# A change to a kernel

A Trainium2 kernel in raw Bass. Each change is traced through the code before it is run; then its result is given, and at the end why.

## The inputs

From the reference program:

~~~python
D_MODEL = 1024
BATCH = 1
SEQ = 256
DEPTH = 2
HEAD_DIM = 64
GLA_HEADS = 4
GLA_WIDTH = GLA_HEADS * HEAD_DIM
GLA_GATE_RANK = 16
GLA_TAU = 16.0
GLA_CHUNK = 64
RWKV_HEADS = 4
RWKV_WIDTH = RWKV_HEADS * HEAD_DIM
RWKV_DECAY_RANK = 64
RWKV_ICLR_RANK = 64
RWKV_VRES_RANK = 32
RWKV_GATE_RANK = 160
RWKV_GN_EPS = 64e-5
NSA_HEADS = 8
NSA_KV_HEADS = 2
NSA_WIDTH = NSA_HEADS * HEAD_DIM
NSA_KV_WIDTH = NSA_KV_HEADS * HEAD_DIM
NSA_CMP_BLOCK = 32
NSA_CMP_STRIDE = 16
NSA_CMP_HIDDEN = 256
NSA_SEL_BLOCK = 64
NSA_N_SELECT = 16
NSA_WINDOW = 512
NSA_SEL_QCHUNK = 32
NSA_WIN_QBLOCK = 128
ROPE_THETA = 10000.0
FFN_HIDDEN = ((8 * D_MODEL + 3 * 256 - 1) // (3 * 256)) * 256
DEEPNORM_ALPHA = (2 * DEPTH) ** 0.25
DEEPNORM_BETA = (8 * DEPTH) ** -0.25
LN_EPS = 1e-5
MASK_NEG = -1e30
GLA_COLS = (GLA_WIDTH, GLA_WIDTH, GLA_WIDTH, GLA_WIDTH, GLA_GATE_RANK)
RWKV_COLS = (RWKV_WIDTH, RWKV_WIDTH, RWKV_WIDTH,
             RWKV_DECAY_RANK, RWKV_ICLR_RANK, RWKV_GATE_RANK)
def setup_inputs(seed=0):
    out = dict(first_inputs(seed))
    for name, value in second_inputs(seed + 1).items():
        if name != "x":
            out[name + "_2"] = value
    return out
def setup_inputs(seed=0):
    import zlib
    import numpy as np
    out = dict(_drawn_inputs(seed))
    spreads = {}
    factors = {'gla_b_a': 3.488,
     'gla_ln_w': 3.44,
     'gla_ln_b': 5.336,
     'rwkv_w2': 3.671,
     'rwkv_a0': 4.145,
     'rwkv_v0': 4.907,
     'rwkv_k_k': 3.708,
     'rwkv_k_a': 3.529,
     'rwkv_ln_w': 2.919,
     'rwkv_ln_b': 4.886,
     'nsa_pos_k': 38.733,
     'nsa_pos_v': 8.0,
     'b_rg_a_2': 24.587,
     'b_rg_x_2': 6.806,
     'sinks_2': 6.31,
     'b_router_2': 3.296,
     'b_gu_2': 8.0,
     'b_down_2': 8.0}
    for name, (base, spread) in spreads.items():
        noise = np.random.default_rng([zlib.crc32(name.encode()), seed]).standard_normal(out[name].shape)
        drawn = base * np.exp(spread * noise) if base else spread * noise
        out[name] = jnp.asarray(drawn.astype(out[name].dtype))
    for name, factor in factors.items():
        out[name] = (out[name] * factor).astype(out[name].dtype)
    return out
~~~

## The kernel

This version passes the check below. Parts that the changes do not touch are left out, as marked.

~~~python
from contextlib import ExitStack
import numpy as np
import concourse.bass as bass
from concourse import mybir
F32 = mybir.dt.float32
I32 = mybir.dt.int32
ALU = mybir.AluOpType
ACT = mybir.ActivationFunctionType
AX = mybir.AxisListType
P = 128
T = 256
NT = T // P
D = 1024
KT = D // P
DEPTH = 2
HD = 64
# ... lines 17 to 26 left out
NE, TOPK = 32, 4
DE = 1024
SLOTS_E = 64
NITEM = NE + T * TOPK // SLOTS_E
MIN_ITEM = T * TOPK // SLOTS_E
LIMIT, SWIGLU_ALPHA = 7.0, 1.702
LRU_C = 8.0
GELU_C, GELU_K = 0.7978845608028654, 0.044715
SLOT = 4096
RING = 4
ADA = 12 // DEPTH
S_IN, S_ADA, S_CMP, S_WO, S_GU, S_DN = 0, 7, 7 + ADA, 9 + ADA, 11 + ADA, 22 + ADA
LAYER_SLOTS = 28 + ADA
# ... lines 40 to 43 left out
N_SLOTS = S_MOE + ITEM_SLOTS * NE
# ... lines 45 to 60 left out
CONST_FIELDS, CONST_COLS = layout([
    ("ident", P), ("diag_add", P), ("prev_add", P), ("pairs", 4 * P), ("levels", 7 * P), ("ones", T),
    ("head_ones", P), ("rot", P), ("cos", T), ("sin", T), ("iota", P), ("cmp_add", 30), ("cmp_any", 2), ("fold", 1), ("part", 1), ("eps", 1)])
def constants():
# ... lines 65 to 79 left out
    half = HD // 2
# ... lines 81 to 103 left out
def program(nc, dram):
    ctx = ExitStack()
    with ctx:
# ... lines 107 to 109 left out
        def S(name):
            if name not in sems:
                sems[name] = ctx.enter_context(nc.semaphore(name))
            return sems[name]
        ring = sb("ring", [P, RING, SLOT])
        X = sb("X", [P, NT, D])
        XT = sb("XT", [P, KT, T])
        OT = XT
        HT = sb("HT", [P, NF, T])
        TOK = sb("TOK", [P, NT, 512])
        NV = sb("NV", [P, NT, 280])
        CST = sb("CST", [P, CONST_COLS])
# ... lines 122 to 125 left out
        SB = sb("SB", [P, 14272])
        SM = sb("SM", [P, 176])
        COND = sb("COND", [P, KT + 6 * KT])
        ps = ctx.enter_context(nc.psum_tensor("ps", [P, 8, 512], F32))
        ITI = SA[:, 5056:5056 + 8 + NITEM].bitcast(I32)
        def cst(name):
            a, b = CONST_FIELDS[name]
            return CST[:, a:b]
# ... lines 134 to 138 left out
        def view(region, at, shape):
            n = int(np.prod(shape))
            v = region[:, at:at + n]
            if len(shape) == 2:
                v = v.rearrange("p (a b) -> p a b", a=shape[0])
            elif len(shape) == 3:
                v = v.rearrange("p (a b c) -> p a b c", a=shape[0], b=shape[1])
            elif len(shape) == 4:
                v = v.rearrange("p (a b c d) -> p a b c d", a=shape[0], b=shape[1], c=shape[2])
            return v
        def bank(b, n=1):
            return ps[:, b:b + n, :].rearrange("p a n -> p (a n)")
        ident = cst("ident")
# ... lines 152 to 156 left out
        def need_slot(eng, i):
            eng.wait_ge(arrived[i % RING], 16 * (i // RING + 1))
# ... lines 159 to 175 left out
        def link(eng, name):
            n = [0]
            def step(ins):
                n[0] += 1
                ins.then_inc(S(name), 1)
            def joined(ins):
                step(ins)
                eng.wait_ge(S(name), n[0])
            return step, joined
        def stream(sp, i):
            if i >= RING:
                name, value = released(i - RING)
                sp.wait_ge(S(name), value)
            sp.dma_start(slot(i), dram["stream"][i]).then_inc(arrived[i % RING], 16)
        def layer_params(sp, l):
# ... lines 191 to 193 left out
            sp.dma_start(PAR[:, 0:LAYER_COLS], dram["layer"][l]).then_inc(S("par_loaded"), 16)
            sp.dma_start(HN[:].rearrange("p a b -> p (a b)"),
                         dram["head_norm"][l:l + 1, :].broadcast_to([P, 1024])).then_inc(S("par_loaded"), 16)
        def norm_params(sp, n):
            if n % 2:
                sp.wait_ge(S("x_ready"), n)
            else:
                sp.wait_ge(S("mix_ready"), n + 1)
# ... lines 202 to 213 stand in the diff
                        norm_params(sp, 2 * l)
                    if s == S_GU + 8:
                        norm_params(sp, 2 * l + 1)
                        if l + 1 < DEPTH:
                            layer_params(sp, l + 1)
                        else:
                            for n in range(2):
                                sp.dma_start(GAINS[:, n, :], dram["gains"][n:n + 1, :].broadcast_to([P, D])).then_inc(S("gain_loaded"), 16)
        def turned_bank(n):
            return (0, 4, 0, 4, 0, 1)[n]
        def transpose_x_pe(pe, n, src, ready):
            b0 = turned_bank(n)
            for t in range(NT):
                pe.wait_ge(S(ready[t][0]), ready[t][1])
                for b in range(4):
                    for k in range(2):
                        m = pe.transpose(ps[:, b0 + b, (k * NT + t) * P:(k * NT + t + 1) * P],
                                         src[:, t, (2 * b + k) * P:(2 * b + k + 1) * P], ident)
                    if t == NT - 1:
                        m.then_inc(S("xt_ps"), 1)
# ... lines 234 to 274 left out
        def project_act(act, l, groups):
            for g in groups:
                act.wait_ge(S("proj_ready"), 15 * l + g + 1)
                if g < 10:
                    to, n = HT[:, 2 * g:2 * g + 2, :].rearrange("p a t -> p (a t)"), 512
                elif g == 10:
                    to, n = HT[:, 20, :], T
                elif g < 13:
                    to, n = NV[:, g - 11, :], 280
                else:
                    to, n = TOK[:, g - 13, :], 512
                nc.scalar.activation(to, ps[:, proj_bank(g), 0:n], ACT.Copy,
                                     scale=HD ** -0.5 if g == 0 else 1.0).then_inc(S("proj_evac"), 1)
        def mix_dve(v, l, I, L):
            v.wait_ge(S("proj_evac"), 15 * l + 7)
            v.wait_ge(S("par_loaded"), 32 * (l + 1))
            HX = HT[:, T_R:T_MISC + 1, :]
            MD = view(SB, 0, [9, T])
            I(nc.vector.tensor_tensor(MD[:, :, 1:T], HX[:, :, 0:T - 1], HX[:, :, 1:T], ALU.subtract))
            L(nc.vector.tensor_scalar(MD[:, :, 0:1], HX[:, :, 0:1], -1.0, None, ALU.mult))
            for j in range(9):
                ins = nc.vector.scalar_tensor_tensor(out=HX[:, j, :], in0=MD[:, j, :], scalar=par("mu")[:, j:j + 1],
# ... lines 297 to 299 left out
            ins.then_inc(S("mixed"), 1)
            v.wait_ge(S("mixed"), l + 1)
        def head_norm_dve(v, I, L, src, eps, which, n, XC, SQ2):
            s8, v8, d8, r8 = (SM[:, 8 * i:8 * i + 8] for i in range(4))
            X8 = XC.rearrange("p (a b) -> p a b", b=HD)
            L(nc.vector.tensor_reduce(s8, src, AX.X, ALU.add))
            L(nc.vector.tensor_scalar(s8, s8, 1.0 / HD, None, ALU.mult))
            L(nc.vector.tensor_tensor(X8, src, s8.unsqueeze(2).broadcast_to([P, 8, HD]), ALU.subtract))
            L(nc.vector.tensor_tensor(SQ2, XC, XC, ALU.mult))
            L(nc.vector.tensor_reduce(v8, SQ2.rearrange("p (a b) -> p a b", b=HD), AX.X, ALU.add))
# ... lines 310 to 312 left out
            L(nc.vector.tensor_tensor(X8, X8, r8.unsqueeze(2).broadcast_to([P, 8, HD]), ALU.mult))
            X2 = XC.rearrange("p (t c) -> p t c", t=NT)
            v.wait_ge(S("par_loaded"), 32 * (n // 2 + 1))
            L(nc.vector.tensor_tensor(X2, X2, HN[:, which:which + 1, :].broadcast_to([P, NT, 256]), ALU.mult))
            L(nc.vector.tensor_tensor(X2, X2, HN[:, which + 1:which + 2, :].broadcast_to([P, NT, 256]), ALU.add))
        def head_norm_act(act, n):
            act.wait_ge(S("head_var"), n + 1)
            nc.scalar.activation(SM[:, 16:24], SM[:, 8:16], ACT.Sqrt).then_inc(S("head_std"), 1)
        G_LB, G_T0, G_T1 = view(SA, 0, [2, T]), view(SA, 512, [2, T]), view(SA, 1024, [2, T])
        G_EK = [view(SA, 1536 + 512 * i, [2, T]) for i in range(2)]
# ... lines 323 to 328 stand in the diff
                              HT[M_GA:M_GA + 16, T_MISC, :], start=True, stop=True)
            m.then_inc(S("gla_z"), 1)
# ... lines 331 to 359 left out
        def gla_decay_act(act, l, L):
# ... lines 361 to 363 left out
            nc.scalar.activation(G_T0, G_T0, ACT.Ln, bias=cst("ones")[:, 0:1]).then_inc(S("gla_lp"), 1)
# ... lines 365 to 374 left out
        def gla_decay_dve(v, l, I, L):
            v.wait_ge(S("gla_z"), l + 1)
            for c in range(2):
                ins = nc.vector.tensor_scalar(G_T1[:, c, :], ps[:, 4, c * T:(c + 1) * T], par("b_a")[:, c:c + 1], None, ALU.add)
                if c == 0:
                    I(ins)
            ins.then_inc(S("gla_zb"), 1)
# ... lines 382 to 385 left out
                (I if c == 0 else L)(nc.vector.tensor_tensor_scan(G_LB[:, c, :], cst("ones"), G_T1[:, c, :], 0.0,
                                                                  ALU.mult, ALU.add))
# ... lines 388 to 459 left out
        def rwkv_gates_act(act, l, I):
            act.wait_ge(S("rw_z"), l + 1)
            for b, to, bias in ((6, LW, "w0"), (7, AA, "a0")) + (((4, SV, "v0"),) if l else ()):
                for c in range(2):
                    ins = nc.scalar.activation(to[:, c, :], ps[:, b, c * T:(c + 1) * T], ACT.Sigmoid,
                                               bias=par(bias)[:, c:c + 1])
                    I(ins)
            nc.scalar.activation(GT, ps[:, 5, :].rearrange("p (t c) -> p t c", t=NT), ACT.Copy).then_inc(S("rw_gates"), 1)
# ... lines 468 to 488 left out
                    L(nc.vector.tensor_tensor_scan(LC[:, c, j * P:(j + 1) * P], cst("ones")[:, 0:P],
                                                   LW[:, c, j * P:(j + 1) * P], 0.0, ALU.mult, ALU.add))
# ... lines 491 to 527 left out
        def rwkv_values_act(act, l):
            act.wait_ge(S("rw_vt_ps"), l + 1)
            nc.scalar.activation(VT, ps[:, 7, :].rearrange("p (t c) -> p t c", t=NT), ACT.Copy).then_inc(S("rw_vt"), 1)
# ... lines 531 to 552 left out
        def rwkv_bk_act(act, l):
            act.wait_ge(S("rw_bk_ps"), l + 1)
            nc.scalar.activation(BK, ps[:, 7, :].rearrange("p (t c) -> p t c", t=2), ACT.Copy).then_inc(S("rw_bk"), 1)
        def rwkv_init_dve(v, l, I, L):
# ... lines 557 to 563 stand in the diff
            nc.vector.tensor_copy(TT, idb).then_inc(S("rw_init"), 1)
        def rwkv_mask_dve(v, l, u):
            v.wait_ge(S("rw_pairs"), 8 * l + u + 1)
            nc.vector.tensor_tensor(MM[:, u, :, :].rearrange("p a s -> p (a s)"), ps[:, 5 + u % 2, :], cst("pairs"),
                                    ALU.mult).then_inc(S("rw_mm"), 1)
        def inverse_level_dve(v, l, s):
            n, us = s // 2, slice(4 * (s % 2), 4 * (s % 2) + 4)
            if s >= 2:
                v.wait_ge(S("rw_z_ps"), 14 * l + s - 1)
            lev = cst("levels")[:, n * P:(n + 1) * P].unsqueeze(1).broadcast_to([P, 4, P])
            nc.vector.tensor_tensor(MK[:, us, :], MM[:, us, 0, :], lev, ALU.mult).then_inc(S("rw_mk"), 1)
        def inverse_update_dve(v, l, s):
            us = slice(4 * (s % 2), 4 * (s % 2) + 4)
# ... lines 577 to 608 left out
        def inverse_product_act(act, l, s):
# ... lines 610 to 613 left out
            nc.scalar.activation(ZM[:, g:g + 4, :].rearrange("p u s -> p (u s)"), ps[:, 5, :], ACT.Copy).then_inc(S("rw_zc"), 1)
# ... lines 615 to 633 left out
        def chunk_out_pe(pe, l, j):
# ... lines 635 to 643 left out
            for c in range(2):
# ... lines 645 to 647 left out
                for h in range(2 * c, 2 * c + 2):
                    to = ps[:, 7, (4 * j + h) * HD:(4 * j + h + 1) * HD]
                    pe.matmul(to, MM[:, 4 * j + h, 1, :], US[:, h * HD:(h + 1) * HD], start=j == 0, stop=False,
                              skip_group_check=True)
                    m = pe.matmul(to, MM[:, 4 * j + h, 3, :], VT[:, j, h * HD:(h + 1) * HD], start=False, stop=True,
                                  skip_group_check=True)
# ... lines 654 to 664 left out
        def chunk_state_dve(v, l, I):
            v.wait_ge(S("rw_s_ps"), l + 1)
            for h in range(4):
                c, rows = h // 2, slice(HD * (h % 2), HD * (h % 2) + HD)
                ins = nc.vector.tensor_scalar(S0[rows, c, h % 2, :], ps[rows, 5, c * HD:(c + 1) * HD],
# ... lines 670 to 672 left out
            ins.then_inc(S("rw_s"), 1)
# ... lines 674 to 709 left out
        def cmp_pool(pool, l):
# ... lines 711 to 716 left out
            for i, (tile, emb) in enumerate(((T_KC, "pos_k"), (T_VC, "pos_v"))):
                for g in range(2):
                    rows = slice(HD * g, HD * (g + 1))
                    src = HT[rows, tile, :].rearrange("p (c j w) -> p w j c", j=8, w=2)
                    pos = par(emb)[rows, :].rearrange("p (j w) -> p w j", w=2)
                    for w in range(2):
                        for half in range(2):
                            ins = nc.gpsimd.tensor_tensor(
# ... lines 725 to 727 left out
                            ins.then_inc(S("cmp_blocks"), 1)
# ... lines 729 to 784 left out
        NU = len(FIRST_UNITS)
# ... lines 786 to 792 left out
        def attention_keys(kind, g):
            rows = slice(HD * g, HD * (g + 1))
# ... lines 795 to 803 left out
        def attention_scores_pe(pe, n):
# ... lines 805 to 807 left out
            rows = slice(HD * g, HD * (g + 1))
# ... lines 809 to 846 left out
        def attention_out_act(act, n):
            kind, t, g = UNITS[n]
            kw = min(width(kind, t), P)
            for k in range(key_tiles(n)):
# ... lines 851 to 854 left out
                nc.scalar.activation(N_PT[0:kw, x % 4, :], ps[0:kw, turn_bank(n, k), :], ACT.Copy).then_inc(S("att_pt"), 1)
# ... lines 856 to 883 left out
        def attention_scale_dve(v, n, L):
# ... lines 885 to 897 left out
            nc.vector.tensor_tensor(to, to, rg.unsqueeze(2).broadcast_to([P, 4, w]), ALU.mult).then_inc(S("att_p"), 1)
        def attention_merge_dve(v, n, I):
            v.wait_ge(S("att_pv"), tiles_before(n))
            for t in range(NT):
                ins = nc.vector.tensor_copy(OT[:, 4 if n <= NU * DEPTH else 0:8 if n <= NU * DEPTH else 4, t * P:(t + 1) * P],
# ... lines 903 to 905 left out
            ins.then_inc(S("nsa_out"), 1)
# ... lines 907 to 918 left out
        def layer_norm_dve(v, n, b0, ready, L, tiles=range(NT)):
            for t in tiles:
# ... lines 921 to 933 left out
                nc.vector.tensor_tensor(X[:, t, :], X[:, t, :], LNB, ALU.add).then_inc(S("x_tile" if t == 0 else "x_ready"), 1)
                v.wait_ge(S("x_tile" if t == 0 else "x_ready"), n + 1)
        def layer_norm_act(act, n, tiles=range(NT)):
            for t in tiles:
                s, q, r = SM[:, 80 + t:81 + t], SM[:, 84 + t:85 + t], SM[:, 88 + t:89 + t]
                act.wait_ge(S("ln_mean"), 2 * n + t + 1)
                nc.scalar.activation(SQ, X[:, t, :], ACT.Square, bias=s, accum_out=q).then_inc(S("ln_sq"), 1)
# ... lines 941 to 999 left out
        def second_sp(sp):
            for done in ("gla_out", "rw_out", "nsa_out"):
                sp.wait_ge(S(done), DEPTH)
            sp.dma_start(PAR[:, 0:SECOND_COLS], dram["second"]).then_inc(S("par2_loaded"), 16)
            sp.dma_start(SM[:, 128:168], dram["small"].broadcast_to([P, 40])).then_inc(S("par2_loaded"), 16)
# ... lines 1005 to 1007 left out
            sp.dma_start(LNW, dram["gains"][2:3, :].broadcast_to([P, D])).then_inc(S("gain_loaded"), 16)
# ... lines 1009 to 1012 left out
        def modulation_pe(pe, l, i):
            n = ADA * l + i
            if i < ADA:
                need_slot(pe, l * LAYER_SLOTS + S_ADA + i)
                w = slot(l * LAYER_SLOTS + S_ADA + i).rearrange("p (k n) -> p k n", k=KT)
            if i:
                pe.wait_ge(S("mod_part"), n)
                for b in range(4):
                    m = pe.matmul(ps[:, 0, 384 + 4 * i - 4 + b:385 + 4 * i - 4 + b], PART[:, b * P:(b + 1) * P], cst("fold"),
# ... lines 1022 to 1029 left out
        def modulation_act(act, l, i):
            n = ADA * l + i
            act.wait_ge(S("mod_ready"), n + 1)
            if n:
                act.wait_ge(S("mod_sum"), n)
# ... lines 1035 to 1041 stand in the diff
            v.wait_ge(S("mod"), DEPTH)
            if m >= 2:
                v.wait_ge(S("mod_ps"), m - 1)
            nc.vector.tensor_tensor(DG[m % 2], ident.unsqueeze(1).broadcast_to([P, KT, P]),
                                    MODC[:, KT * m:KT * (m + 1)].unsqueeze(2).broadcast_to([P, KT, P]),
                                    ALU.mult).then_inc(S("mod_diag"), 1)
        def spread_pe(pe, m):
# ... lines 1049 to 1051 left out
            for c in range(2):
                x = pe.matmul(ps[:, 4 + 2 * (m % 2) + c, :], cst("ones")[:, 0:P],
                              DG[m % 2][:, 4 * c:4 * c + 4, :].rearrange("p k n -> p (k n)"), start=True, stop=True)
            x.then_inc(S("mod_ps"), 1)
        def spread_act(act, m):
            act.wait_ge(S("mod_ps"), m + 1)
            nc.scalar.activation(MOD[:, m, :], bank(4 + 2 * (m % 2), 2), ACT.Copy).then_inc(S("mod_rows"), 1)
        def rms_act(act, n, t, ready):
# ... lines 1060 to 1062 left out
            nc.scalar.activation(SQ2, X[:, t, :], ACT.Square, accum_out=SM[:, 92 + t:93 + t]).then_inc(S("rms_sq"), 1)
            act.wait_ge(S("rms_var"), 2 * n + t + 1)
            nc.scalar.activation(SM[:, 96 + t:97 + t], SM[:, 94 + t:95 + t], ACT.Sqrt).then_inc(S("rms_std"), 1)
# ... lines 1066 to 1102 left out
        def project2_act(act, groups):
            for g in groups:
# ... lines 1105 to 1111 left out
                nc.scalar.activation(to, src, ACT.Copy).then_inc(S("proj2_evac"), 1)
        LSL = SM[:, 100:104]
        def lam_act(act, L):
            lam = par2("lam")
            act.wait_ge(S("par2_loaded"), 32)
            L(nc.scalar.activation(SM[:, 104:108], lam, ACT.Abs))
            L(nc.scalar.activation(SM[:, 104:108], SM[:, 104:108], ACT.Exp, scale=-1.0))
            nc.scalar.activation(SM[:, 104:108], SM[:, 104:108], ACT.Ln, bias=cst("ones")[:, 0:1]).then_inc(S("lru_act"), 1)
# ... lines 1120 to 1141 left out
        def lru_dve(v, I, L):
# ... lines 1143 to 1148 left out
            for d in range(1, 4):
                for c in range(4):
                    ins = nc.vector.scalar_tensor_tensor(out=XC2[:, c, d:T], in0=xr[:, c, 0:T - d],
# ... lines 1152 to 1157 left out
            ins.then_inc(S("lru_dve"), 1)
# ... lines 1159 to 1163 left out
            for c in range(4):
                ins = nc.vector.tensor_scalar(RA[:, c, :], RA[:, c, :], LSL[:, c:c + 1], None, ALU.mult)
                if c < 3:
                    I(ins)
            ins.then_inc(S("lru_dve"), 1)
# ... lines 1169 to 1196 left out
        def merge_root_act(act, a):
            ks, b = branch(a)
            act.wait_ge(S("merge_ss"), a + 1)
            nc.scalar.activation(ROWS[:, a, :], ps[:, b, 0:T], ACT.Sqrt, scale=1.0 / 512, bias=cst("eps")).then_inc(S("merge_rms"), 1)
        def merge_scale_dve(v, a, I, L):
# ... lines 1202 to 1205 left out
            for k in ks:
                ins = nc.vector.scalar_tensor_tensor(out=OT[:, k, :], in0=OT[:, k, :], scalar=gain[:, k % 4:k % 4 + 1],
# ... lines 1208 to 1210 left out
            ins.then_inc(S("merge_scaled"), 1)
# ... lines 1212 to 1227 left out
        def residual_dve(v, t, I, L):
            v.wait_ge(S("mix2_ready"), t + 1)
            if t == NT - 1:
                v.sem_inc(S("moe_slot"), RING)
# ... lines 1232 to 1234 left out
            nc.vector.tensor_tensor(X[:, t, :], X[:, t, :], YT, ALU.add).then_inc(S("x_tile" if t == 0 else "x_ready"), 1)
            v.wait_ge(S("x_tile" if t == 0 else "x_ready"), 2 * DEPTH + 1)
# ... lines 1237 to 1245 left out
        OH, OX, OW = (view(SB, 12288 + NITEM * i, [NITEM])[0:NE, :] for i in range(3))
        RNKT = view(SB, 12544, [T])
        GTT = view(SA, 4800, [T])
        def router_pe(pe):
            pe.wait_ge(S("xt_ready"), 4 * 6)
            pe.wait_ge(S("x_ready"), 2 * DEPTH + 1)
# ... lines 1252 to 1258 left out
            strict, ones = cst("pairs")[:, 0:P], cst("ones")[:, 0:P]
            pe.matmul(ps[:, 1, 0:NE], strict, SEL[:, 0, :], start=True, stop=True)
            pe.matmul(ps[:, 1, NE:2 * NE], strict, SEL[:, 1, :], start=True, stop=False)
            pe.matmul(ps[:, 1, NE:2 * NE], ones, SEL[:, 0, :], start=False, stop=True)
            for t in range(NT):
                m = pe.matmul(ps[0:NE, 1, 2 * NE:2 * NE + 1], SEL[:, t, :], ones[:, 0:1], start=t == 0, stop=t == NT - 1)
            m.then_inc(S("counts"), 1)
            pe.wait_ge(S("nxt"), 1)
            pe.matmul(ps[0:NE, 0, P:P + 1], cst("pairs")[0:NE, P:P + NE], NXT, start=True, stop=True).then_inc(S("item_end"), 1)
            for t in range(NT):
                m = pe.transpose(ps[0:NE, 2, t * P:(t + 1) * P], RNK[:, t, :], ident)
            m.then_inc(S("rank_t_ps"), 1)
            pe.wait_ge(S("gates"), 1)
            for t in range(NT):
                m = pe.transpose(ps[0:NE, 1, t * P:(t + 1) * P], GT2[:, t, :], ident)
            m.then_inc(S("gates_t_ps"), 1)
            pe.wait_ge(S("owner"), 1)
            pe.matmul(ps[0:1, 0, 256:256 + NITEM], cst("part")[0:NE, :], OH, start=True, stop=True)
            m = pe.matmul(ps[0:1, 0, 384:384 + NITEM], ones[0:NE, 0:1], OH, start=True, stop=True)
            m.then_inc(S("owner_ps"), 1)
            pe.wait_ge(S("gates_t"), 1)
            for t in range(NT):
                pe.matmul(ps[:, 3, t * NITEM:(t + 1) * NITEM], RNKT[0:NE, t * P:(t + 1) * P], OH, start=True, stop=False)
                pe.matmul(ps[:, 3, t * NITEM:(t + 1) * NITEM], ones[0:NE, :], OW, start=False, stop=True)
# ... lines 1283 to 1289 stand in the diff
                                  start=True, stop=True)
        def router_act(act):
            act.wait_ge(S("top"), 1)
            for t in range(NT):
                nc.scalar.activation(GT2[:, t, :], LG[:, t, :], ACT.Exp, bias=NEGM[:, t:t + 1]).then_inc(S("gate_exp"), 1)
        def router_dve(v, I, L):
            v.wait_ge(S("counts"), 1)
            L(nc.vector.tensor_tensor(LG, ps[:, 0, 0:2 * NE].rearrange("p (t e) -> p t e", t=NT),
                                      BR.unsqueeze(1).broadcast_to([P, NT, NE]), ALU.add))
# ... lines 1299 to 1301 left out
            fourth = M8[:, :, TOPK - 1:TOPK].broadcast_to([P, NT, NE])
            I(nc.vector.tensor_tensor(EQ, LG, fourth, ALU.is_equal))
            L(nc.vector.tensor_tensor(SEL, LG, fourth, ALU.is_gt))
            L(nc.vector.tensor_reduce(REM, SEL, AX.X, ALU.add))
            for t in range(NT):
                I(nc.vector.tensor_tensor_scan(CUM[:, t, :], cst("ones")[:, 0:NE], EQ[:, t, :], 0.0, ALU.mult, ALU.add))
            L(nc.vector.tensor_scalar(REM, REM, -1.0, float(TOPK), ALU.mult, ALU.add))
            L(nc.vector.tensor_tensor(CUM, CUM, REM.unsqueeze(2).broadcast_to([P, NT, NE]), ALU.is_le))
# ... lines 1310 to 1317 left out
            nc.vector.tensor_reduce(NXT, OVER, AX.X, ALU.add).then_inc(S("nxt"), 1)
# ... lines 1319 to 1323 left out
            nc.vector.tensor_tensor(GT2, GT2, RSUM.unsqueeze(2).broadcast_to([P, NT, NE]), ALU.mult).then_inc(S("gates"), 1)
# ... lines 1325 to 1330 left out
            L(nc.vector.scalar_tensor_tensor(out=OH, in0=OX, scalar=0.0, in1=OH, op0=ALU.is_ge, op1=ALU.mult))
            nc.vector.scalar_tensor_tensor(out=OW, in0=OX, scalar=-float(SLOTS_E), in1=OH, op0=ALU.mult,
# ... lines 1333 to 1338 left out
            L(nc.vector.tensor_reduce(SM[0:1, 108:109], valid, AX.X, ALU.add))
            nc.vector.tensor_copy(ITI[0:1, 0:1], SM[0:1, 108:109]).then_inc(S("items"), 1)
# ... lines 1341 to 1346 left out
        hid = HT[:].rearrange("p a t -> p (a t)")
        XE = view(hid, 0, [KT, P])
        EH, EHT, EY = view(hid, 1024, [512]), view(hid, 1536, [4, P]), view(hid, 2048, [512])
        EPT = view(hid, 2560, [T])
# ... lines 1351 to 1357 stand in the diff
            return eng.value_load(ITI[0:1, 0:1], min_val=MIN_ITEM // 2, max_val=NITEM // 2)
# ... lines 1359 to 1364 stand in the diff
                    for b in range(ITEM_SLOTS):
                        k = q * ITEM_SLOTS + b
# ... lines 1367 to 1378 stand in the diff
        def moe_pe(pe):
            with pe.Fori(0, moe_pairs(pe)) as it:
                for q in range(2):
                    if q == 0:
                        pe.wait_ge(S("moe_p"), it + 1)
                        pe.wait_ge(S("moe_y_evac"), it * 2 + 1)
                        for k in range(KT):
                            for t in range(NT):
                                m = pe.matmul(ps[:, 2 + k // 4, (k % 4) * P:(k % 4 + 1) * P], HF[:, t, k * P:(k + 1) * P],
                                              EP0[:, t, :, :].rearrange("p a s -> p (a s)"), start=t == 0, stop=t == NT - 1)
# ... lines 1389 to 1394 stand in the diff
                        for k in range(2):
                            for a in range(2):
# ... lines 1397 to 1413 stand in the diff
                        for k in range(4):
                            for c in range(2):
# ... lines 1416 to 1432 stand in the diff
                    if q == 0:
                        act.wait_ge(S("moe_xe_ps"), it + 1)
                        for g in range(2):
                            nc.scalar.activation(XE[:, 4 * g:4 * g + 4, :].rearrange("p k s -> p (k s)"), ps[:, 2 + g, :],
# ... lines 1437 to 1452 stand in the diff
            with v.Fori(0, pairs) as it:
                for q in range(2):
                    for t in range(NT):
                        nc.vector.tensor_scalar(EPW[:, q, t, :, :], both, RANK[:, t, bass.ds(it * 2 + q, 1)],
                                                GATE[:, t, bass.ds(it * 2 + q, 1)], ALU.is_equal, ALU.mult)
# ... lines 1458 to 1482 stand in the diff
            v.wait_ge(S("moe_done"), 1)
            for t in range(NT):
                L(nc.vector.tensor_tensor(YT, bank(4 + 2 * t, 2), MOD[:, 5, :], ALU.mult))
                nc.vector.tensor_tensor(X[:, t, :], X[:, t, :], YT, ALU.add).then_inc(S("x_tile" if t == 0 else "x_ready"), 1)
                v.wait_ge(S("x_tile" if t == 0 else "x_ready"), 2 * DEPTH + 2)
            v.wait_ge(S("gain_loaded"), 48)
            for t in range(NT):
                rms_dve(v, 2, t, L)
                nc.vector.scalar_tensor_tensor(out=X[:, t, :], in0=X[:, t, :], scalar=SM[:, 98 + t:99 + t], in1=LNW,
# ... lines 1492 to 1615 left out
        def _(sp):
# ... lines 1617 to 1620 left out
            sp.dma_start(dram["out"].rearrange("(t p) d -> p t d", p=P), X[:]).then_inc(S("stored"), 16)
            sp.wait_ge(S("stored"), 16)
        @block.gpsimd
        def _(pool):
            for l in range(DEPTH):
# ... lines 1626 to 1634 stand in the diff
                project_pe(pe, l, (5,))
                rwkv_norm_pe(pe, l)
                project_pe(pe, l, (6,))
# ... lines 1638 to 1640 left out
                transpose_x_pe(pe, 2 * l + 1, X, (("x_tile", 2 * l + 1), ("x_ready", 2 * l + 1)))
# ... lines 1642 to 1658 left out
            transpose_x_pe(pe, 5, HF, (("h_tile", 2), ("h_ready", 2)))
            router_pe(pe)
            moe_pe(pe)
# ... lines 1662 to 1668 stand in the diff
                rwkv_ranks_act(act, l, I)
                project_act(act, l, (9,))
                gla_decay_act(act, l, L)
                rwkv_gates_act(act, l, I)
                project_act(act, l, (10,))
                gla_query_act(act, l)
                project_act(act, l, (11, 12))
                rwkv_decay_act(act, l, I)
                rwkv_values_act(act, l)
                project_act(act, l, (13, 14))
# ... lines 1679 to 1681 left out
                for t in range(NT):
                    layer_norm_act(act, 2 * l + 1, (t,))
                    if l == DEPTH - 1:
                        rms_act(act, 0, t, (("x_tile", "x_ready")[t], 2 * DEPTH))
# ... lines 1686 to 1701 left out
            for t in range(NT):
                rms_act(act, 1, t, (("x_tile", "x_ready")[t], 2 * DEPTH + 1))
            router_act(act)
            moe_act(act)
            for t in range(NT):
                rms_act(act, 2, t, (("x_tile", "x_ready")[t], 2 * DEPTH + 2))
# ... lines 1708 to 1714 stand in the diff
                rwkv_square_dve(v, l, I, L)
                gla_decay_dve(v, l, I, L)
# ... lines 1717 to 1723 stand in the diff
                for t in range(NT):
                    layer_norm_dve(v, 2 * l + 1, 4, ("down_ready", 7 * l + 6), L, (t,))
                    if l == DEPTH - 1:
                        modulated_dve(v, 0, t, L)
            v.wait_ge(S("par2_loaded"), 32)
# ... lines 1729 to 1750 left out
def lay_out(a):
# ... lines 1752 to 1755 left out
    stream = np.zeros((N_SLOTS, P, SLOT), f)
    layer = np.zeros((DEPTH, P, LAYER_COLS), f)
    head_norm = np.zeros((DEPTH, 4 * 256), f)
    def put(to, fields, name, value, rows=slice(0, P), at=0):
        x = fields[name][0] + at
        to[rows, x:x + value.shape[1]] = value
    for l in range(DEPTH):
# ... lines 1763 to 1776 left out
        rows = np.concatenate([np.arange(512), 512 + qperm])
# ... lines 1778 to 1811 left out
    rows = np.concatenate([qperm, 512 + np.arange(512)])
    stream[S_WO2:S_MOE] = slots_of(a["w_out_2"][0][rows], 512)
    moe = stream[S_MOE:].reshape(NE, ITEM_SLOTS, P, SLOT)
    moe[:, 0:4] = a["w_gu_2"][0].reshape(NE, 4, 2, P, 2 * DE).transpose(0, 1, 3, 2, 4).reshape(NE, 4, P, SLOT)
    moe[:, 4:6] = a["w_down_2"][0].reshape(NE, 2, 4, P, D).transpose(0, 1, 3, 2, 4).reshape(NE, 2, P, SLOT)
    second = np.zeros((P, SECOND_COLS), f)
    F2 = SECOND_FIELDS
    put(second, F2, "conv_w", a["conv_w_2"][0].reshape(4, 4, P).transpose(2, 1, 0).reshape(P, 16))
    put(second, F2, "conv_b", channels(a["conv_b_2"][0]))
    for field, name in (("rg_a", "w_rg_a_2"), ("rg_x", "w_rg_x_2")):
        for c in range(4):
            for h in range(2):
                put(second, F2, field, a[name][0][2 * c + h], slice(HD * h, HD * (h + 1)), c * P + h * HD)
# ... lines 1825 to 1829 left out
    put(second, F2, "router", a["w_router_2"][0].reshape(KT, P, NE).transpose(1, 0, 2).reshape(P, KT * NE))
    return {
        "x": a["x"][0], "stream": stream, "layer": layer, "head_norm": head_norm, "second": second,
        "ln": np.stack([a[n][l] for l in range(DEPTH) for n in ("ln1_w", "ln1_b", "ln2_w", "ln2_b")]),
# ... lines 1834 to 1840 stand in the diff
    import concourse.bacc as bacc
    from concourse.bass_utils import run_bass_kernel_spmd
    nc = bacc.Bacc("TRN2", target_bir_lowering=False, num_devices=1)
    arrays = {f"in_{k}": np.ascontiguousarray(v) for k, v in lay_out(inputs).items()}
    dram = {k[3:]: nc.dram_tensor(k, v.shape, F32, kind="ExternalInput").ap() for k, v in arrays.items()}
    dram["out"] = nc.dram_tensor("out_0", (T, D), F32, kind="ExternalOutput").ap()
    program(nc, dram)
    r = run_bass_kernel_spmd(nc, [arrays], core_ids=[0])
    return r.results[0]["out_0"].reshape(1, T, D)
~~~

## The check

Each version is built for the chip and then run in the instruction-level simulator with its race detector on. The run must end, and the outputs must be finite and agree with the reference within bounds. A version can fail by a data race, a semaphore race, a deadlock, NaN or inf, wrong values, a read of memory that it has not written, or a refusal by the build. The simulator fills memory that was never written with NaN and refuses most reads of bytes that still belong to an earlier tile.

## Change 1, to the kernel above

~~~diff
--- before.py
+++ after.py
@@ -202,12 +202,16 @@
             sp.dma_start(LNW, dram["ln"][2 * n:2 * n + 1, :].broadcast_to([P, D])).then_inc(S("ln_loaded"), 16)
             sp.dma_start(LNB, dram["ln"][2 * n + 1:2 * n + 2, :].broadcast_to([P, D])).then_inc(S("ln_loaded"), 16)
         def first_sp(sp):
-            sp.dma_start(X[:], dram["x"].rearrange("(t p) d -> p t d", p=P)).then_inc(S("start_loaded"), 16)
-            sp.dma_start(CST[:], dram["const"]).then_inc(S("start_loaded"), 16)
+            sp.dma_start(X[:], dram["x"].rearrange("(t p) d -> p t d", p=P)).then_inc(S("x_loaded"), 16)
+            sp.dma_start(CST[:, 0:P], dram["const"][:, 0:P]).then_inc(S("x_loaded"), 16)
+            stream(sp, 0)
+            need_slot(sp, 0)
+            sp.dma_start(CST[:, P:CONST_COLS], dram["const"][:, P:CONST_COLS]).then_inc(S("start_loaded"), 16)
             sp.dma_start(COND[:], dram["cond"]).then_inc(S("start_loaded"), 16)
             for l in range(DEPTH):
                 for s in range(LAYER_SLOTS):
-                    stream(sp, l * LAYER_SLOTS + s)
+                    if l + s:
+                        stream(sp, l * LAYER_SLOTS + s)
                     if l == 0 and s == 1:
                         layer_params(sp, 0)
                     if s == S_WO + RING:
@@ -323,6 +327,8 @@
         G_KH = [view(SA, 2560 + 512 * i, [2, T]) for i in range(2)]
         G_ST = view(SA, 3584, [4, 384])
         def gla_gate_pe(pe, l):
+            if l == 0:
+                pe.wait_ge(S("start_loaded"), 32)
             pe.wait_ge(S("mixed"), l + 1)
             for c in range(2):
                 m = pe.matmul(ps[:, 4, c * T:(c + 1) * T], par("misc")[M_GA:M_GA + 16, c * P:(c + 1) * P],
@@ -557,7 +563,7 @@
             v.wait_ge(S("rw_bonus"), l + 1)
             I(nc.vector.memset(S0, 0.0))
             L(nc.vector.tensor_copy(SM[:, 32:40], ps[:, 4, 0:8]))
-            v.wait_ge(S("start_loaded"), 48)
+            v.wait_ge(S("start_loaded"), 32)
             L(nc.vector.tensor_copy(CR, COND[:, 0:KT].unsqueeze(2).broadcast_to([P, KT, 32])))
             idb = ident.unsqueeze(1).broadcast_to([P, 8, P])
             I(nc.vector.tensor_copy(TM, idb))
@@ -1035,7 +1041,7 @@
             nc.scalar.activation(PART, ps[:, 4, :], ACT.Copy).then_inc(S("mod_part"), 1)
         def modulation_dve(v, l):
             v.wait_ge(S("mod_sum"), ADA * (l + 1))
-            v.wait_ge(S("start_loaded"), 48)
+            v.wait_ge(S("start_loaded"), 32)
             to = MODC[:, 4 * ADA * l:4 * ADA * (l + 1)]
             nc.vector.tensor_tensor(to, to, ps[:, 0, 384:384 + 4 * ADA], ALU.add).then_inc(S("mod"), 1)
         def spread_dve(v, m):
@@ -1283,7 +1289,7 @@
             for t in range(NT, 2 * NT):
                 m = pe.matmul(ps[:, 3, t * NITEM:(t + 1) * NITEM], GTT[0:NE, (t - NT) * P:(t - NT + 1) * P], OH, start=True, stop=True)
             m.then_inc(S("places_ps"), 1)
-            pe.wait_ge(S("par2_loaded"), 48)
+            pe.wait_ge(S("par2_loaded"), 64)
             for t in range(NT):
                 for c in range(2):
                     pe.matmul(ps[:, 4 + 2 * t + c, :], GTT[0:NE, t * P:(t + 1) * P], BD[0:NE, c * 512:(c + 1) * 512],
@@ -1351,7 +1357,8 @@
         EG, EU, ES = (view(hid, 2816 + 512 * i, [512]) for i in range(3))
         EP0 = view(hid, 4352, [NT, 2, SLOTS_E])
         EPW = view(hid, 4608, [2, NT, 2, SLOTS_E])
-        BG = [view(SB, 10240 + 1024 * q, [2, 512]) for q in range(2)]
+        BGU = view(SB, 10240, [2, 2, 512])
+        EOW = view(hid, 5120, [2, SLOTS_E])
         PAIR_SLOTS = 2 * ITEM_SLOTS
         def moe_pairs(eng):
             eng.wait_ge(S("items"), 1)
@@ -1359,6 +1366,7 @@
         def moe_sp(sp):
             sp.wait_ge(S("h_ready"), 2)
             sp.dma_start(BD[0:NE, :], dram["b_down"]).then_inc(S("par2_loaded"), 16)
+            sp.dma_start(BGU[0:NE, :, :, :].rearrange("p h a n -> p (h a n)"), dram["b_gu"]).then_inc(S("par2_loaded"), 16)
             with sp.Fori(0, moe_pairs(sp)) as it:
                 for q in range(2):
                     e = sp.value_load(ITI[0:1, bass.ds(it * 2 + 8 + q, 1)], min_val=0, max_val=NE - 1)
@@ -1367,12 +1375,6 @@
                         sp.wait_ge(S("moe_slot"), it * PAIR_SLOTS + k + 1)
                         sp.dma_start(slot(S_MOE + k), dram["stream"][bass.ds(e * ITEM_SLOTS + S_MOE + b, 1), :, :]
                                      .rearrange("a p n -> (a p) n")).then_inc(arrived[(S_MOE + k) % RING], 16)
-                        if b == 0:
-                            sp.wait_ge(S("moe_bias_used"), it * 2 + q + 1)
-                            for half in range(2):
-                                sp.dma_start(BG[q][HD * half:HD * (half + 1), :, :].rearrange("p a n -> p (a n)"),
-                                             dram["b_gu"][bass.ds(e * 2 + half, 1), :].broadcast_to([SLOTS_E, 1024])
-                                             ).then_inc(S("moe_bias"), 16)
         def need_moe_slot(pe, it, k):
             i = S_MOE + k
             pe.wait_ge(arrived[i % RING], it * (16 * PAIR_SLOTS // RING) + 16 * (i // RING + 1))
@@ -1389,6 +1391,10 @@
                         m.then_inc(S("moe_xe_ps"), 1)
                         pe.wait_ge(S("moe_xe"), it * 2 + 2)
                     pe.wait_ge(S("moe_gu_evac"), it * 2 + q + 1)
+                    for a in range(2):
+                        for half in range(2):
+                            pe.matmul(ps[HD * half:HD * (half + 1), a, :], EOW[0:NE, q, :], BGU[0:NE, half, a, :],
+                                      start=True, stop=False, skip_group_check=True)
                     for b in range(4):
                         need_moe_slot(pe, it, q * ITEM_SLOTS + b)
                         w = slot(S_MOE + q * ITEM_SLOTS + b).rearrange("p (k a h n) -> p k a h n", k=2, a=2, h=2)
@@ -1397,17 +1403,20 @@
                                 for half in range(2):
                                     m = pe.matmul(ps[HD * half:HD * (half + 1), a, :],
                                                   XE[:, 2 * b + k, q * SLOTS_E:(q + 1) * SLOTS_E], w[:, k, a, half, :],
-                                                  start=b + k == 0, stop=b + k == 4, skip_group_check=True)
+                                                  start=False, stop=b + k == 4, skip_group_check=True)
                         m.then_inc(S("moe_slot"), 1)
+                    pe.wait_ge(S("moe_pt"), it * 2 + q + 1)
+                    pe.wait_ge(S("moe_y_evac"), it * 2 + q + 1)
+                    moe_return_pe(pe)
+                    for t in range(NT):
+                        m = pe.transpose(ps[:, 3, t * P:(t + 1) * P], EPW[:, q, t, :, :].rearrange("p h s -> p (h s)"), ident)
+                    m.then_inc(S("moe_pt_ps"), 1)
                     pe.wait_ge(S("moe_h"), it * 2 + q + 1)
                     for f in range(4):
                         m = pe.transpose(ps[:, 2, f * P:(f + 1) * P], EH[:, f * P:(f + 1) * P], ident)
                     m.then_inc(S("moe_ht_ps"), 1)
+                    pe.wait_ge(S("moe_pt"), it * 2 + q + 2)
                     pe.wait_ge(S("moe_ht"), it * 2 + q + 1)
-                    for t in range(NT):
-                        m = pe.transpose(ps[:, 2, t * P:(t + 1) * P], EPW[:, q, t, :, :].rearrange("p h s -> p (h s)"), ident)
-                    m.then_inc(S("moe_pt_ps"), 1)
-                    pe.wait_ge(S("moe_y_evac"), it * 2 + q + 1)
                     for b in range(2):
                         need_moe_slot(pe, it, q * ITEM_SLOTS + 4 + b)
                         w = slot(S_MOE + q * ITEM_SLOTS + 4 + b).rearrange("p (k c n) -> p k c n", k=4, c=2)
@@ -1416,17 +1425,16 @@
                                 m = pe.matmul(ps[HD * c:HD * (c + 1), 3, :], EHT[:, k, HD * b:HD * (b + 1)], w[:, k, c, :],
                                               start=b + k == 0, stop=b + k == 4, skip_group_check=True)
                         m.then_inc(S("moe_slot"), 1)
-                    pe.wait_ge(S("moe_pt"), it * 2 + q + 1)
-                    pe.wait_ge(S("moe_y_evac"), it * 2 + q + 2)
-                    for t in range(NT):
-                        for c in range(2):
-                            rows = slice(HD * c, HD * (c + 1))
-                            m = pe.matmul(ps[:, 4 + 2 * t + c, :], EPT[rows, t * P:(t + 1) * P], EY[rows, :],
-                                          start=False, stop=True, skip_group_check=True)
-                    m.then_inc(S("moe_sc"), 1)
             pe.wait_ge(S("moe_last"), 1)
-            for t in range(1):
-                pe.transpose(ps[:, 0, 0:P], ident, ident).then_inc(S("moe_done"), 1)
+            moe_return_pe(pe)
+            pe.transpose(ps[:, 0, 0:P], ident, ident).then_inc(S("moe_done"), 1)
+        def moe_return_pe(pe):
+            for t in range(NT):
+                for c in range(2):
+                    rows = slice(HD * c, HD * (c + 1))
+                    m = pe.matmul(ps[:, 4 + 2 * t + c, :], EPT[rows, t * P:(t + 1) * P], EY[rows, :],
+                                  start=False, stop=True, skip_group_check=True)
+            m.then_inc(S("moe_sc"), 1)
         def moe_act(act):
             with act.Fori(0, moe_pairs(act)) as it:
                 for q in range(2):
@@ -1437,16 +1445,15 @@
                                                  ACT.Copy).then_inc(S("moe_xe"), 1)
                     act.wait_ge(S("moe_g"), it * 2 + q + 1)
                     nc.scalar.activation(ES, EG, ACT.Sigmoid, scale=SWIGLU_ALPHA).then_inc(S("moe_sig"), 1)
+                    act.wait_ge(S("moe_pt_ps"), it * 2 + q + 1)
+                    act.wait_ge(S("moe_sc"), it * 2 + q + 1)
+                    nc.scalar.activation(EPT, ps[:, 3, 0:T], ACT.Copy).then_inc(S("moe_pt"), 1)
                     act.wait_ge(S("moe_ht_ps"), it * 2 + q + 1)
                     nc.scalar.activation(EHT.rearrange("p f s -> p (f s)"), ps[:, 2, :], ACT.Copy).then_inc(S("moe_ht"), 1)
-                    act.wait_ge(S("moe_pt_ps"), it * 2 + q + 1)
-                    act.wait_ge(S("moe_sc"), it * 2 + q + 1)
-                    nc.scalar.activation(EPT, ps[:, 2, 0:T], ACT.Copy).then_inc(S("moe_pt"), 1)
         def moe_dve(v):
             v.sem_inc(S("moe_gu_evac"), 1)
-            v.sem_inc(S("moe_y_evac"), 1)
-            v.sem_inc(S("moe_sc"), 1)
-            v.sem_inc(S("moe_bias_used"), 2)
+            nc.vector.memset(EPT, 0.0).then_inc(S("moe_pt"), 1)
+            nc.vector.memset(EY, 0.0).then_inc(S("moe_y_evac"), 1)
             pairs = moe_pairs(v)
             iota = cst("iota")[:, 0:SLOTS_E]
             both = iota.unsqueeze(1).broadcast_to([P, 2, SLOTS_E])
@@ -1458,25 +1465,22 @@
                 for q in range(2):
                     for t in range(NT):
                         ins = nc.vector.tensor_scalar(EP0[:, t, q, :], iota, RANK[:, t, bass.ds(it * 2 + q, 1)], None, ALU.is_equal)
+                for q in range(2):
+                    ins = nc.vector.tensor_scalar(EOW[0:NE, q, :], cst("ones")[0:NE, 0:SLOTS_E], OH[:, bass.ds(it * 2 + q, 1)],
+                                                  None, ALU.mult)
                 ins.then_inc(S("moe_p"), 1)
                 for q in range(2):
                     v.wait_ge(S("moe_slot"), it * PAIR_SLOTS + (RING + q * ITEM_SLOTS + 4))
-                    v.wait_ge(S("moe_bias"), it * 64 + 32 * (q + 1))
-                    nc.vector.tensor_tensor(EG, ps[:, 0, :], BG[q][:, 0, :], ALU.add).then_inc(S("moe_v"), 1)
-                    nc.vector.tensor_tensor(EU, ps[:, 1, :], BG[q][:, 1, :], ALU.add).then_inc(S("moe_gu_evac"), 1)
-                    v.wait_ge(S("moe_v"), it * 4 + 2 * q + 1)
-                    nc.vector.tensor_scalar(EG, EG, LIMIT, None, ALU.min).then_inc(S("moe_g"), 1)
+                    nc.vector.tensor_scalar(EG, ps[:, 0, :], LIMIT, None, ALU.min).then_inc(S("moe_g"), 1)
+                    nc.vector.tensor_scalar(EU, ps[:, 1, :], LIMIT, -LIMIT, ALU.min, ALU.max).then_inc(S("moe_gu_evac"), 1)
                     v.wait_ge(S("moe_gu_evac"), it * 2 + q + 2)
-                    nc.vector.tensor_scalar(EU, EU, LIMIT, -LIMIT, ALU.min, ALU.max).then_inc(S("moe_bias_used"), 1)
-                    v.wait_ge(S("moe_bias_used"), it * 2 + q + 3)
                     v.wait_ge(S("moe_g"), it * 2 + q + 1)
                     nc.vector.scalar_tensor_tensor(out=EU, in0=EU, scalar=1.0, in1=EG, op0=ALU.add,
                                                    op1=ALU.mult).then_inc(S("moe_v"), 1)
-                    v.wait_ge(S("moe_v"), it * 4 + 2 * q + 2)
+                    v.wait_ge(S("moe_v"), it * 2 + q + 1)
                     v.wait_ge(S("moe_sig"), it * 2 + q + 1)
                     nc.vector.tensor_tensor(EH, EU, ES, ALU.mult).then_inc(S("moe_h"), 1)
                     v.wait_ge(S("moe_slot"), it * PAIR_SLOTS + (RING + q * ITEM_SLOTS + 6))
-                    v.wait_ge(S("moe_sc"), it * 2 + q + 1)
                     nc.vector.tensor_copy(EY, ps[:, 3, :]).then_inc(S("moe_y_evac"), 1)
             v.sem_inc(S("moe_last"), 1)
         def final_dve(v, I, L):
@@ -1626,9 +1630,8 @@
                 cmp_pool(pool, l)
         @block.tensor
         def _(pe):
-            pe.wait_ge(S("start_loaded"), 48)
             for l in range(DEPTH):
-                transpose_x_pe(pe, 2 * l, X, (("x_tile", 2 * l), ("x_ready", 2 * l)) if l else (("start_loaded", 48),) * 2)
+                transpose_x_pe(pe, 2 * l, X, (("x_tile", 2 * l), ("x_ready", 2 * l)) if l else (("x_loaded", 32),) * 2)
                 project_pe(pe, l, range(5))
                 gla_gate_pe(pe, l)
                 rwkv_ranks_pe(pe, l)
@@ -1662,7 +1665,7 @@
         @block.scalar
         def _(act):
             I, L = link(act, "act_step")
-            act.wait_ge(S("start_loaded"), 48)
+            act.wait_ge(S("start_loaded"), 32)
             for l in range(DEPTH):
                 act.wait_ge(S("par_loaded"), 32 * (l + 1))
                 project_act(act, l, range(9))
@@ -1708,7 +1711,7 @@
         @block.vector
         def _(v):
             I, L = link(v, "dve_step")
-            v.wait_ge(S("start_loaded"), 48)
+            v.wait_ge(S("start_loaded"), 32)
             for l in range(DEPTH):
                 transpose_x_dve(v, 2 * l)
                 mix_dve(v, l, I, L)
@@ -1717,7 +1720,7 @@
                 rwkv_prepare_dve(v, l, I, L)
                 mixers_dve(v, l, I, L)
                 if l == 0:
-                    v.wait_ge(S("start_loaded"), 48)
+                    v.wait_ge(S("x_loaded"), 32)
                 layer_norm_dve(v, 2 * l, 0, ("mix_ready", 2 * l + 1), L)
                 transpose_x_dve(v, 2 * l + 1)
                 ffn_dve(v, l, L)
@@ -1834,7 +1837,7 @@
         "cond": np.concatenate([channels(a["c_2"][0]), channels(a["b_ada_2"][0])], 1), "small": np.concatenate([a["b_router_2"][0], a["sinks_2"][0]])[None],
         "gains": np.stack([a["g_mix_2"][0], a["g_ffn_2"][0], a["g_final_2"]]),
         "b_down": a["b_down_2"][0],
-        "b_gu": a["b_gu_2"][0].reshape(NE, 2, 2, 512).transpose(0, 2, 1, 3).reshape(2 * NE, 1024),
+        "b_gu": a["b_gu_2"][0].reshape(NE, 2, 2, 512).transpose(0, 2, 1, 3).reshape(NE, 2048),
         "const": constants(),
     }
 def kernel(**inputs):
~~~

### Trace

1. Hunks in order.
 - `first_sp`: X and `CST[:, 0:P]` signal `x_loaded` (32). Slot 0 streams and SP waits for it. The rest of CST and COND signal `start_loaded` (32).
 - `gla_gate_pe`: `start_loaded` 32 at layer 0.
 - `rwkv_init_dve`, `modulation_dve`: 48 becomes 32.
 - `router_pe`: `par2_loaded` 64.
 - `BG` becomes `BGU` (SB 10240..12288); new `EOW` (hid 5120..5248).
 - `moe_sp`: one BGU load; the per-item bias loads go.
 - `moe_pe`: bias matmuls into banks 0 and 1; EPW transposes move to bank 3; the return matmuls run one item late, with a last one after the loop.
 - `moe_act`: the EPT copy moves before EHT and reads bank 3.
 - `moe_dve`: memsets of EPT and EY; EOW writes; the bias adds go; the `moe_sc` wait before the EY copy goes.
 - Engine heads: new start waits. `lay_out`: `b_gu` is [NE, 2048].

2. Start loads. Can PE read X or ident early? `transpose_x_pe` at layer 0 waits `("x_loaded", 32)`, which is the total of two DMAs of 16, so both have landed. SP blocks in `need_slot(sp, 0)` only on `arrived[0] >= 16`. `stream(sp, 0)` has no release wait because 0 < RING. `if l + s:` then skips only slot 0, so slot 0 is loaded once.

3. Does DVE read ident (`idb`) in `rwkv_init_dve` with only `start_loaded`? Its `rw_bonus` wait and the earlier `proj_evac` chain come after PE's `x_loaded` wait, so the order is carried through PE. PE's shown CST constants outside ident come after the wait in `gla_gate_pe`. The body of `project_pe` is left out. ACT and DVE wait `start_loaded` 32 at their heads, which is the new total.

4. Bias layout. `b_gu` reshaped (NE, 2, 2, 512) and transposed (0, 2, 1, 3) is [e, half, a, n]; `BGU[0:NE, half, a, :]` uses the same order. The matmul has K = 32, M = 64, N = 512: stationary `EOW[0:NE, q, :]`, moving BGU, both on partitions 0..31. EOW is ones times `OH[:, it*2+q]`, the expert's one-hot column, so the product is that expert's bias in all 64 rows.

5. Accumulation flags. The bias matmul has `start=True` on partitions 0..63 or 64..127 of bank a. The Trainium skill's PSUM page says the first matmul clears bits over the bank and the quadrants it writes. Half 0 clears quadrants 0 and 1, half 1 clears 2 and 3, so neither spoils the other. The main matmuls have `start=False` and add. `b + k == 4` is true only at (3, 1), the last.

6. Space and loads. EPW is 4608 + 2*2*2*64 = 5120, where EOW starts, ending at 5248. HT has at least tile 20 (`HT[:, 20, :]`), so at least 21*256 = 5376 columns. BGU covers 2048 columns and ends at 12288, where OH begins. BD and BGU bring `par2_loaded` from 32 to 64, and PE waits 64 before BD and therefore before BGU. The BGU DMA now starts after `h_ready` 2 rather than after `items`. Most of the SB map is left out, so the earlier users of 10240..12288 cannot be checked.

7. Item 0 counts. The memsets give `moe_pt` = 1 and `moe_y_evac` = 1. PE passes both waits of `it*2+q+1` = 1, adds zeros, and `moe_sc` = 1. EPW transposes give `moe_pt_ps` = 1. ACT, after the sigmoid, waits `moe_pt_ps` 1 and `moe_sc` 1, writes EPT, `moe_pt` = 2. DVE finishes EH on `moe_sig` 1; PE transposes EH to bank 2; ACT makes EHT; PE waits `moe_pt` 2 and `moe_ht` 1, then writes bank 3. DVE copies EY, `moe_y_evac` = 2. No cycle is left. ACT's first `moe_pt` increment follows PE's wait for 1, so two sources cannot swap.

8. A middle item, n = 5 (it = 2, q = 1). PE waits `moe_pt` 6 and `moe_y_evac` 6, that is item 4's EPT and EY, then returns item 4. EPT is overwritten after `moe_sc` 6, so that read is finished. Bank 3: item 4's EY read is ended by `moe_y_evac` 6, and ACT's EPT read is ended by `moe_pt` 7 before the down matmuls. Bank 2 is guarded by `moe_ht`, and XE's banks by `moe_xe`. The removed `moe_sc` wait on DVE is covered: the `moe_slot` wait for +6 comes from PE matmuls issued after the return, and the TensorE page says matmuls complete in order.

9. DVE chain. `moe_v` now has one increment per item and the wait is `it*2+q+1`, matching. EPW and EOW of the next trip are written after the last `moe_slot` wait, which follows PE's reads of both. `moe_p` sits on the last EOW write, behind EP0 and EPW on the same queue.

10. The last item, N - 1. The loop body on PE no longer waits for that item's EY copy; its in-loop waits reach `moe_y_evac` N. The copy raises it to N + 1. After the loop PE does only `pe.wait_ge(S("moe_last"), 1)` and then `moe_return_pe(pe)`, which reads `EY[rows, :]`. Does `moe_last` carry the copy's completion? DVE's end is `nc.vector.tensor_copy(EY, ps[:, 3, :]).then_inc(S("moe_y_evac"), 1)` and, after the loop, a bare `v.sem_inc(S("moe_last"), 1)`. No wait on `moe_y_evac` stands between them.

11. The PSUM page says semaphore operations are sequencer-only and that the sequencer waits only for earlier instructions to be dispatched, so an increment on a trailing one is not a completion signal. The copy covers 512 columns, so `moe_last` can reach 1 while it still runs, and the final return can read EY during the write. Before the change the return waited `moe_y_evac` at `it*2+q+2`, which was that copy's own increment; `moe_last` then guarded only a transpose of ident into bank 0. EPT is safe, since PE waited its last `moe_pt` in the loop.

12. Could something else order it? `moe_done` comes after the read. The ACT loop does not touch EY. The loop branch on DVE is sequencer work. No printed line closes this pair. Only a completion-ordered `sem_inc` in the builder would, and no printed line shows one.

13. Ranking. The only fault found is the unordered pair on EY: DVE's last copy against PE's final return. Its other face would be a stale last item, but a race detector should meet the pair first. The early BGU load is unresolved and ranks below. The forecast is a data race, with the doubt that `sem_inc` may be modelled as following the engine's earlier work.

Verdict before the run: it fails with a data race (chance of passing: 40 in 100).

### Result

The version failed with a data race.

~~~text
RaceCondition: Single-core race (core 0)
READ(HT) without proper synchronization with prior op WRITE(HT) which is DVE instruction #1093, but this READ is only synchronized with DVE instructions through #1092.
Prior Instruction I-6610 : DVE TensorCopy wait:S[moe_slot]>=R[DVE_tmp_6607] out=[dt.float32@HT_set+2048:[[5632, 128], [1, 512]]] in=[dt.float32@ps_set+1536:[[4096, 128], [1, 512]]]  update:S[moe_y_evac]++1
Current Instruction I-4211 :  PE Matmult wait:S[moe_last]>=1 out=[dt.float32@ps_set+2048:[[4096, 128], [1, 512]]] in=[dt.float32@HT_set+2048:[[5632, 64], [1, 512]], dt.float32@HT_set+2560:[[5632, 64], [1, 128]]] start_tensor_calc=False stop_tensor_calc=True tile_size=(64, 128) tile_position=(0, 0) 
~~~

## Trying a fix

Steps 10 and 11 found it: WRITE(HT), DVE #1093 (I-6610), is the `EY` copy at HT+2048; I-4211 is the final return's matmul, ordered by `moe_last` only through #1092. A repair can put the copy's completion before that increment; a DVE wait there leaves PE's deferral intact.

~~~diff
--- before.py
+++ after.py
@@ -1483,4 +1483,5 @@
                     v.wait_ge(S("moe_slot"), it * PAIR_SLOTS + (RING + q * ITEM_SLOTS + 6))
                     nc.vector.tensor_copy(EY, ps[:, 3, :]).then_inc(S("moe_y_evac"), 1)
+                    v.wait_ge(S("moe_y_evac"), it * 2 + q + 2)
             v.sem_inc(S("moe_last"), 1)
         def final_dve(v, I, L):
~~~

The memset gives `moe_y_evac` 1 and item `it * 2 + q` raises it to `it * 2 + q + 2`, so DVE waits for its own copy, and `moe_last` follows the last one. The copy depends on nothing issued after the wait, so no cycle arises. The message concerns the final return, after the loop's items, so little remains unseen: the final bank reads and the values, where the new bias path or left-out users of the `BGU` columns could still show a fault. Chance of passing: 86 in 100.

The patched version passed the check.

The run confirms that DVE's wait orders the last `EY` copy before `moe_last`; it was not made on a chip. The patch cures the fault but adds more order than needed: only the last copy lacked a waiter, yet DVE now waits for its own copy at every item, so its later instructions no longer issue while that copy runs. PE's deferred return stays. The printed code shows no second place to mend.

## Why change 1 failed

The deciding rule is on the Trainium skill's PSUM page: semaphore operations run on the sequencer, which waits for earlier instructions to be dispatched, not completed. Before the change each return waited for its own copy's increment, and `moe_last` guarded only a transpose of `ident`. The fault is real on a chip too: `moe_last` may rise while the copy runs, so the last return can read stale `EY`.

The trace in hindsight. Steps 10 and 11 decided it, and step 12 rightly found nothing else that orders the pair. The counts hold on recounting: `moe_y_evac` ends at N + 1 against a last in-loop wait of N on PE, and item 5 waits for 6. The result settles step 13's doubt: the checker does not treat `sem_inc` as following the completion of the engine's earlier work. The patched version keeps the early BGU load, so step 6's open question, which rested on the left-out SB map, closes for the simulator only. Step 3 also left the body of `project_pe` unseen.

To carry over. When work is moved out of a loop behind an existing end-of-loop semaphore, check whether that semaphore is raised by the completing producer or by a bare sequencer increment, and count whether the last trip's own completion is still waited for.
